# A change to a kernel

A Trainium2 kernel in raw Bass. Each change is traced through the code before it is run; then its result is given, and at the end why.

## The inputs

From the reference program:

~~~python
D_MODEL = 1024
BATCH = 1
SEQ = 256
DEPTH = 2
CHUNK = 64
Q_BLOCK = 128
NORM_EPS = 1e-6
NEG_INF = -1e30
N_EVEN = (DEPTH + 1) // 2
N_ODD = DEPTH // 2
RWKV_HEAD_DIM = 64
RWKV_WIDTH = D_MODEL // 2
RWKV_HEADS = RWKV_WIDTH // RWKV_HEAD_DIM
DECAY_LORA = 64
ICLR_LORA = 64
GATE_LORA = 160
RWKV_GN_EPS = 1e-5 * RWKV_HEAD_DIM
RWKV_SPLITS = (RWKV_WIDTH, 2 * RWKV_WIDTH, 3 * RWKV_WIDTH,
               3 * RWKV_WIDTH + DECAY_LORA, 3 * RWKV_WIDTH + DECAY_LORA + ICLR_LORA)
RWKV_COLS = 3 * RWKV_WIDTH + DECAY_LORA + ICLR_LORA + GATE_LORA
S5_WIDTH = D_MODEL - RWKV_WIDTH
S5_GROUP = 16
S5_GROUPS = S5_WIDTH // S5_GROUP
S5_STATE = 64
S5_DT_MIN = 1e-3
S5_DT_MAX = 1e-1
IN_COLS = RWKV_COLS + S5_WIDTH
MIX_WIDTH = RWKV_WIDTH + S5_WIDTH
DIFF_HEAD_DIM = 64
DIFF_V_DIM = 2 * DIFF_HEAD_DIM
DIFF_HEADS = D_MODEL // DIFF_V_DIM
DIFF_WIDTH = DIFF_HEADS * DIFF_V_DIM
MEM_LEN = 256
MEM_HEADS = 4
MEM_HEAD_DIM = D_MODEL // MEM_HEADS
D_FF = 2816
N_EXPERTS = 8
TOP_K = 2
def setup_inputs(seed=0):
    out = dict(first_inputs(seed))
    for name, value in second_inputs(seed + 1).items():
        if name != "x":
            out[name + "_2"] = value
    return out
def setup_inputs(seed=0):
    import zlib
    import numpy as np
    out = dict(_drawn_inputs(seed))
    spreads = {}
    factors = {'norm_xattn': 4.277,
     'norm_mem': 3.4,
     'xa_q_gain': 3.645,
     'xa_k_gain': 3.684,
     'rw_k_k': 7.463,
     's5_lam_re': 200.0,
     's5_b_glu': 2.719,
     'da_lam_q1': 25.817,
     'q_norm_2': 3.664,
     'conv_b_2': 5.832,
     'da_q_gain': 4.366,
     'da_k_gain': 4.727,
     'da_lam_k2': 4.632,
     'da_sub_gain': 4.121,
     'moe_b_router': 16.68}
    for name, (base, spread) in spreads.items():
        noise = np.random.default_rng([zlib.crc32(name.encode()), seed]).standard_normal(out[name].shape)
        drawn = base * np.exp(spread * noise) if base else spread * noise
        out[name] = jnp.asarray(drawn.astype(out[name].dtype))
    for name, factor in factors.items():
        out[name] = (out[name] * factor).astype(out[name].dtype)
    return out
~~~

## The kernel

This version passes the check below. Parts that the changes do not touch are left out, as marked.

~~~python
from contextlib import ExitStack
import numpy as np
import concourse.bass as bass
from concourse import mybir
F32 = mybir.dt.float32
F32R = mybir.dt.float32r
ALU = mybir.AluOpType
ACT = mybir.ActivationFunctionType
AX_X = mybir.AxisListType.X
P = 128
T = 256
TT = T // P
D = 1024
DT = D // P
EPS = 1e-6
LAMBDA_INIT = 0.8 - 0.6 * float(np.exp(-0.3))
RING = 7
CHUNK = 2048
D_FF = 2816
FT = D_FF // P
N_EXPERTS = 8
D_FE = 3584
ET = D_FE // P
# ... lines 24 to 29 left out
def const_arrays():
# ... lines 31 to 49 left out
    rows = [strict, upto, strict, -upto]
# ... lines 51 to 55 left out
    half = 16
# ... lines 57 to 75 left out
        self.sem, self.base, self.total = sem, 0, 0
    def tick(self, n=1):
        self.total += n
        return n
    def at(self, n):
        return self.base + n
class Chunk:
    def __init__(self, slot, use, src, dst, pos):
        self.slot, self.use, self.src, self.dst, self.pos = slot, use, src, dst, pos
        self.release = None
def build(nc, ins, out, stop):
    with ExitStack() as ctx:
# ... lines 88 to 90 left out
        def sig(name):
            if name not in signals:
                signals[name] = Signal(ctx.enter_context(nc.semaphore(name)))
# ... lines 94 to 99 stand in the diff
        ones = sb("ones", P)
        half_ones = sb("half_ones", P)
# ... lines 102 to 105 left out
        bank = [ctx.enter_context(nc.psum_tensor(f"bank{i}", [P, 512], F32)) for i in range(8)]
        EPS_COL, ZERO_COL, GN_COL, RS_COL, NLAM, ONE_COL, HALFPI = range(7)
        used = [0]
        def take(*shape):
            n = int(np.prod(shape))
            v = scratch[:, used[0]:used[0] + n]
            used[0] += n
            assert used[0] <= SCRATCH, used[0]
            names = " ".join(f"a{k}" for k in range(len(shape)))
            if len(shape) == 1:
                return v
            return v.rearrange(f"p ({names}) -> p {names}", **{f"a{k}": shape[k] for k in range(len(shape))})
        def take_parts(name, *shape):
            used[0] += -used[0] % 8
            start = used[0]
            take(*shape)
            return nc.alloc_sbuf_tensor_at(name, [P, *shape], F32R, offset=scratch_at + 4 * start)
        def release(mark=0):
            used[0] = mark
        fence = sig("fence")
        tiles_done = sig("tiles_done")
        landed = [sig(f"landed{i}") for i in range(RING)]
        phases = [0]
        block = ctx.enter_context(nc.Block())
        def end_phase():
            phases[0] += 1
            n = 4 * phases[0]
            for body in (block.tensor, block.vector, block.scalar, block.gpsimd):
                @body
                def _(eng):
                    eng.drain().then_inc(fence.sem, 1)
                    eng.wait_ge(fence.sem, n)
# ... lines 138 to 155 left out
        def need(pe, c):
            pe.wait_ge(landed[c.slot].sem, 16 * (c.use + 1))
# ... lines 158 to 161 left out
        def ordered(eng, s, ins_):
            ins_.then_inc(s.sem, s.tick())
            eng.wait_ge(s.sem, s.total)
# ... lines 165 to 167 left out
        at = [0]
# ... lines 169 to 198 left out
        at[0] = 2 * P
# ... lines 200 to 216 left out
        NORM_AT = OP_AT - 5 * T - 8
# ... lines 218 to 223 left out
        x_col = scratch[:, NORM_AT + 2 * T:NORM_AT + 2 * T + 8]
# ... lines 225 to 229 left out
        class Weights:
# ... lines 231 to 235 left out
            def add(self, chunks):
                first = len(self.chunks)
# ... lines 238 to 267 left out
        x_summed, x_rooted, h_new = sig("x_summed"), sig("x_rooted"), sig("h_new")
# ... lines 269 to 274 left out
        def tile3(pe, c, a, x, ready=None):
# ... lines 276 to 286 left out
        def rows3(pe, c, t, x, ready=None):
# ... lines 288 to 327 left out
        def sum_x(pe, full=True, rows=False):
            pe.wait_ge(x_gathered.sem, flow["gathered"])
            if full:
                mm = pe.matmul(bank[7][:, 0:T], ones[:], x_sum, start=True, stop=True)
            for t in range(TT if rows else 0):
                mm = pe.matmul(bank[7][:, T + 2 * t:T + 2 * t + 2], x_sum[:, t * P:(t + 1) * P], ones[:, 0:2], start=True,
                               stop=True)
            mm.then_inc(x_summed.sem, x_summed.tick())
        def root_x(act, full=True, rows=False):
            act.preload_act_table_set(LN_EXP)
            act.wait_ge(x_summed.sem, x_summed.at(1))
            ends = []
            if full:
                ends.append((x_log, bank[7][:, 0:T], x_root))
            if rows:
                ends.append((x_col[:, 4:8], bank[7][:, T:T + 4], x_col[:, 0:4]))
            for log, src, _ in ends:
                i_ = act.activation(log, src, ACT.Ln, scale=1.0 / D, bias=misc[:, EPS_COL:EPS_COL + 1])
                i_.then_inc(act_own.sem, act_own.tick())
            act.wait_ge(act_own.sem, act_own.total)
            for n, (log, _, dst) in enumerate(ends):
                i_ = act.activation(dst, log, ACT.Exp, scale=-0.5)
            i_.then_inc(x_rooted.sem, x_rooted.tick())
        def out_and_carry(c0, ready, gain, plain=False):
# ... lines 352 to 782 left out
        def up_and_down(xp, acts, c0, free, ready, after=None, wide=False):
# ... lines 784 to 847 left out
            act.wait_ge(sig("multiplied").sem, sig("multiplied").at(i + 1))
            act.activation(acts[:, 0, i], prod[:, i % 2], ACT.Copy).then_inc(sig("acts_hi").sem, sig("acts_hi").tick())
# ... lines 850 to 877 left out
                act.wait_ge(sig("bias_boarded").sem, 16)
                act.dma_start(board_rows, board[None].to_broadcast([P, 6, 384]))\
                   .then_inc(sig("bias_boarded").sem, sig("bias_boarded").tick(16))
# ... lines 881 to 927 left out
        def load_const(dst, name, where=None):
            s_ = sig("consts_in")
# ... lines 930 to 932 left out
        def diff_mixer(plan_):
# ... lines 934 to 940 left out
            lam_ready, summed_lam, consts_in = sig("lam_ready"), sig("summed_lam"), sig("consts_in")
# ... lines 942 to 944 left out
            ready, first, marks = x_ready(), tile_no[0], []
# ... lines 946 to 998 left out
            def _(dve):
# ... lines 1000 to 1003 left out
                dve.wait_ge(x_rooted.sem, x_rooted.at(1))
# ... lines 1005 to 1066 left out
        def enter(gain, first_chunk):
            rebase()
            @block.scalar
            def _(act):
                weights.upper(act, first_chunk)
                for n in range(DT):
                    carry_hi(act, n, gain, False)
# ... lines 1074 to 1079 stand in the diff
                for n in range(DT):
                    carry_lo(dve, n, gain, False)
# ... lines 1082 to 1084 left out
        def gather_y(y, wait, lead=None):
# ... lines 1086 to 1111 left out
            def _(act):
# ... lines 1113 to 1115 left out
                act.activation(x_root, x_log, ACT.Exp, scale=-0.5).then_inc(x_rooted.sem, x_rooted.tick())
        def out_to_y(c0, ready, y):
            rebase()
            marks, first = [], tile_no[0]
# ... lines 1120 to 1124 left out
            def _(dve):
                for n in range(DT):
                    dve.wait_ge(tiles_done.sem, marks[n])
                    dve.tensor_copy(y[:, n], bank[(first + n) % 4][:, 0:T]).then_inc(evicted.sem, evicted.tick())
                    if n % 2 and n < DT - 1:
                        weights.lower(dve, c0 + n // 2 + SPLITS)
            gather_y(y, lambda act, n: act.wait_ge(evicted.sem, first + n + 1),
# ... lines 1132 to 1141 left out
        def add_y(y, root, post, after):
            added, scaled = sig("h_added"), sig("y_scaled")
            @block.vector
            def _(dve):
                dve.wait_ge(x_rooted.sem, root)
                for n in range(DT + 2):
                    if n < DT:
                        dve.scalar_tensor_tensor(out=y[:, n], in0=y[:, n], scalar=post(n), in1=x_root, op0=ALU.mult,
                                                 op1=ALU.mult).then_inc(scaled.sem, scaled.tick())
# ... lines 1151 to 1156 left out
        def add_and_carry(y, post, gain, left):
            root = x_rooted.total
            rebase()
            added = sig("h_added")
# ... lines 1161 to 1172 left out
        def add_and_norm(y, post, gain, c0, left, xf):
# ... lines 1174 to 1176 left out
            added = sig("h_added")
# ... lines 1178 to 1213 left out
        def hybrid_chunks(l):
            w = ins["w_in_2"][l]
            def of(*starts):
                first = None
                for a in starts:
                    n = weights.add(col_chunks(w, (a, a + 256)))
                    first = n if first is None else first
# ... lines 1221 to 1231 left out
        def hybrid(l, plan_, wide):
# ... lines 1233 to 1246 left out
            root, gates = take(2, T), take(4, TT, 6)
            z, az, lz, lf = (gates[:, i] for i in range(4))
            release(0)
            consts_in, cleared = sig("consts_in"), sig("cleared")
# ... lines 1251 to 1447 left out
                dve.wait_ge(sig("bias_boarded").sem, 48)
# ... lines 1449 to 1933 left out
                def o(i_):
                    ordered(dve, dve_own, i_)
# ... lines 1936 to 2045 left out
        def rwkv(y, v0, mixed, late, plan_):
            kept, room, zone, (r, k, v, lo), lw, om, w = mixed
            memg, v_last = late
            H, CH = 8, T // P
# ... lines 2050 to 2177 left out
                def o(i_):
                    ordered(dve, dve_own, i_)
# ... lines 2180 to 2250 left out
            def _(pe):
# ... lines 2252 to 2337 left out
                for cc in range(CH):
# ... lines 2339 to 2359 left out
                    for hd in range(H):
                        j, s, rows = hd // 2, slice(hd * 64, hd * 64 + 64), rows_of_head(hd)
# ... lines 2362 to 2525 left out
        def moe():
            rebase()
# ... lines 2528 to 2539 stand in the diff
            x, row_l = x_plain, take(E)
            assert used[0] <= NORM_AT
            consts_in = sig("consts_in")
# ... lines 2543 to 2574 stand in the diff
                for t in range(TT):
                    mm = pe.matmul(bank[0][:, 0:E], ones[:], pick[:, t], start=t == 0, stop=t == TT - 1)
                mm.then_inc(placed.sem, placed.tick())
# ... lines 2578 to 2594 stand in the diff
            def _(dve):
                def o(i_):
                    ordered(dve, dve_own, i_)
                def wide(v_):
                    return v_[:, :, None].to_broadcast([P, TT, E])
                def first_of(hit, src, dst):
                    o(dve.tensor_tensor(eq, src, wide(hit), ALU.is_equal))
# ... lines 2602 to 2607 stand in the diff
                for t in range(TT):
                    o(dve.scalar_tensor_tensor(out=lg[:, t], in0=bank[4 + t][:, 0:E], scalar=x_col[:, 2 * t:2 * t + 1],
# ... lines 2610 to 2616 left out
                dve.tensor_tensor(pick, one, two, ALU.add).then_inc(chosen.sem, chosen.tick())
                dve.wait_ge(chosen.sem, chosen.at(2))
                o(dve.tensor_scalar(top[:, 4], top[:, 3], 1.0, None, ALU.add))
                o(dve.reciprocal(top[:, 5], top[:, 4]))
                o(dve.tensor_tensor(top[:, 6], top[:, 3], top[:, 5], ALU.mult))
# ... lines 2622 to 2627 stand in the diff
                o(dve.tensor_scalar(count, bank[0][:, 0:E], float(CROWD), None, ALU.is_gt))
                o(dve.tensor_reduce(crowd[:, 1:2], count, AX_X, ALU.max))
# ... lines 2630 to 2644 stand in the diff
            use0 = list(slot_use)
            srcs = []
# ... lines 2647 to 2649 left out
            NB = D_FE // 512
# ... lines 2651 to 2654 left out
            for k in range(0, ET, 2):
                srcs.append(lambda e, k=k: wd[:, e, k:k + 2, :])
            NC = len(srcs)
            UP = 4 * NB
# ... lines 2659 to 2666 stand in the diff
                sig(n) for n in ("moe_gated", "moe_multiplied", "moe_acts_turned", "moe_acts_hi", "moe_acts_lo", "moe_y_copied",
                                 "moe_back", "moe_added"))
# ... lines 2669 to 2677 stand in the diff
            def chunk_in(eng, e, m, next_=0):
                s_ = m % RING
                eng.wait_ge(landed[s_].sem, e * (16 * per_slot) + 16 * (use0[s_] + m // RING + 1 + next_ * per_slot))
# ... lines 2681 to 2709 stand in the diff
                    for t in range(TT):
# ... lines 2711 to 2717 stand in the diff
                    for q in range(2):
                        m = i // 4 * 4 + 2 * q
# ... lines 2720 to 2726 left out
                wait(pe, g_gate_out, e, 1)
# ... lines 2728 to 2747 left out
            def expert_copies(act, e):
                for m in range(DT):
                    wait(act, g_gathered, e, m + 1)
                    act.activation(xg[:, m, 0:T], bank[4 + m % 4][:, 0:T], ACT.Copy).then_inc(g_fetched.sem, 1)
                wait(act, g_gate_in, e, 1)
                act.activation(gt[:, 0:TT], bank[4][:, 0:TT * T].rearrange("p (a b) -> p a b", b=T), ACT.Copy)\
                   .then_inc(g_gate_out.sem, 1)
                for i in range(ET):
# ... lines 2756 to 2758 left out
                    act.activation(sg[:, i % 2, 0:T], bank[2 * i % 4][:, 0:T], ACT.Silu).then_inc(g_gated.sem, 1)
                wait(act, g_done, e, 2 * ET + ET // 2)
                for s_ in range(TT):
                    for half in range(2):
                        last_ = act.activation(ye[:, s_, half * 512:(half + 1) * 512], bank[4 + 2 * s_ + half][:, :],
# ... lines 2764 to 2770 stand in the diff
                    dve.tensor_tensor(acts[:, i, 0:T], bank[2 * i % 4 + 1][:, 0:T], sg[:, i % 2, 0:T], ALU.mult)\
                       .then_inc(g_multiplied.sem, 1)
                    if i % 4 == 3:
                        dve.sem_inc(weights_lo.sem, 4)
                for i in range(ET // 2):
                    wait(dve, g_done, e, 2 * ET + i + 1)
                    dve.sem_inc(weights_lo.sem, 1)
                wait(dve, g_gate_in, e, 1)
# ... lines 2779 to 2784 left out
            def slot(m, odd):
                return (m + NC * odd) % AHEAD
# ... lines 2787 to 2804 stand in the diff
                def turn(e, i):
                    wait(pe, multiplied, e, i + 1)
                    if i == 1:
                        wait(pe, gate_out, e, 1)
                    if i >= 2:
                        wait(pe, acts_lo, e, i - 1)
                    for q in range(4):
# ... lines 2812 to 2818 stand in the diff
                                wait(pe, multiplied, e, b - 1)
                            for half in range(2):
                                m = 4 * b + 2 * which + half
                                wait(pe, weights_lo, e, m + 1)
                                w = tops(m, odd)
                                for kk in range(4):
                                    k = 4 * half + kk
# ... lines 2826 to 2843 stand in the diff
                    for i in range(ET // 2):
                        m = UP + i
                        wait(pe, weights_lo, e, m + 1)
                        wait(pe, acts_lo, e, i // 2 + 1)
                        w = tops(m, odd)
                        for kk in range(2):
                            k = 2 * i + kk
                            for half in range(2):
                                mm = three(pe, bank[4 + half][:, :], [acts_parts[:, c_, k] for c_ in range(2)],
                                           [v_[:, kk, half * 512:(half + 1) * 512] for v_ in w], k == 0, k == ET - 1)
                        mm.then_inc(done.sem, 1)
                        if i == 0:
# ... lines 2856 to 2864 stand in the diff
                def upper(e, m, odd, next_=0):
# ... lines 2866 to 2879 stand in the diff
                    for m in range(NC):
                        wait(act, done, e, m + 1)
                        if m < UP and m % 4 == 1:
# ... lines 2883 to 2900 stand in the diff
                            j = turned_[m]
                            wait(act, acts_turned, e, j + 1)
                            act.activation(acts_parts[:, 0, 4 * j:4 * j + 4],
# ... lines 2904 to 2929 stand in the diff
                    for m in range(NC):
                        if m < UP and m % 4 == 3:
                            b = m // 4
                            wait(dve, done, e, m + 1)
# ... lines 2934 to 2948 stand in the diff
                        turned_ = {10 + 4 * i: i for i in range(5)}
                        turned_.update({29: 5, 31: 6})
                        if m in turned_:
                            j = turned_[m]
                            wait(dve, acts_hi, e, j + 1)
                            dve.tensor_tensor(acts_parts[:, 1, 4 * j:4 * j + 4],
                                              bank[6 + j % 2][:, :].rearrange("p (a b) -> p a b", b=P),
# ... lines 2956 to 3012 stand in the diff
            pos[0] += E * NC
# ... lines 3014 to 3016 left out
        board_rows = nc.dram_tensor("bias_rows", (P, 6, 384), F32, kind="Internal").ap()
        setup()
        k0, v0, p_ = layer0_mixer()
        ready = cross_attention(0, {"q": p_["q0"]}, (k0, v0))
        out_and_carry(p_["o0"], ready, lambda n: colv("norm_ffn", 1, n))
        swiglu(p_, lambda n: colv("norm_mix", 1, DT + n))
        ready = diff_mixer(p_)
        out_and_carry(p_["da_o"], ready, lambda n: colv("norm_xattn", 1, DT + n))
        ready = cross_attention(1, {"q": p_["q1"], "k": p_["kv1"], "v": p_["kv1"] + 4})
# ... lines 3026 to 3041 left out
        def _(sp):
            last = [(None, None)] * RING
            for c in plan:
# ... lines 3045 to 3047 left out
                if last[c.slot][0] is not None:
                    sp.wait_ge(*last[c.slot])
                sp.dma_start(c.dst, c.src).then_inc(landed[c.slot].sem, 16)
# ... lines 3051 to 3073 left out
~~~

## The check

Each version is built for the chip and then run in the instruction-level simulator with its race detector on. The run must end, and the outputs must be finite and agree with the reference within bounds. A version can fail by a data race, a semaphore race, a deadlock, NaN or inf, wrong values, a read of memory that it has not written, or a refusal by the build. The simulator fills memory that was never written with NaN and refuses most reads of bytes that still belong to an earlier tile. The race detector takes semaphore waits and drains, with what follows from them, as order. Queue order serves between TensorE's matmuls and transposes, except in the row-tile case below; on another engine it does not order a compute instruction's write after an earlier compute instruction's read, whatever the distance. It also counts as data races, when nothing orders them, two engines on one PSUM bank and 32-partition quadrant, reads included; two matmuls from different row tiles of one tiling mode into one bank and quadrant; and two Pool instructions in which different Q7 cores both read or both write the same 16 partitions, the cores being counted from each operand's start partition. A wait on an engine's compute instruction covers its earlier compute instructions. Most reads of SBUF or PSUM bytes last written under another tensor's name are refused, padding included.

## Change 1, to the kernel above

~~~diff
--- before.py
+++ after.py
@@ -94,6 +94,7 @@
             return signals[name]
         h = sb("h", DT, T)
         memn = sb("memn", DT, T)
+        memn_at = nc.sbuf_base - 4 * DT * T
         ring = sb("ring", RING, CHUNK)
         col = sb("col", 5 * P)
         ident = sb("ident", P)
@@ -1074,6 +1075,9 @@
                     carry_square(act, n)
                 for c in range(1, SPLITS):
                     weights.upper(act, first_chunk + c)
+                act.wait_ge(sig("bias_boarded").sem, 32)
+                act.dma_start(memn[:, 0:6], bass.AP(board_rows.tensor, P - 1, [[6 * 384 - 1, P], [384, 6], [1, T]]))\
+                   .then_inc(sig("bias_boarded").sem, sig("bias_boarded").tick(16))
             @block.vector
             def _(dve):
                 weights.lower(dve, first_chunk)
@@ -2528,12 +2532,16 @@
             release(0)
             E = N_EXPERTS
             mark = used[0]
-            xt = take(TT, D)
+            xt_parts = [take_parts("xt_hi", TT, D),
+                        nc.alloc_sbuf_tensor_at("xt_lo", [P, TT, D], F32R, offset=memn_at)]
+            minus = take_parts("minus", P)
             slots, before = take(T), take(P)
             wr, lg, row_b = take(DT, E), take(TT, E), take(E)
             eq, one, two, two_l = (take(TT, E) for _ in range(4))
             pick_, gates_, place_ = take(TT, E + 1), take(TT, E + 1), take(TT, E + 1)
             pick, gates, place = (v_[:, :, 0:E] for v_ in (pick_, gates_, place_))
+            scaled_gates = take(TT, E + 1)
+            choice, share = take(TT, 2), take(2)
             count, crowd = take(E), take(E)
             top = take(8, TT)
             routing = used[0]
@@ -2543,32 +2551,32 @@
             ready = x_ready()
             @block.gpsimd
             def _(pool):
-                for v_ in (pick_, gates_, place_):
+                for v_ in (pick_, gates_, place_, scaled_gates):
                     pool.memset(v_[:, :, E:E + 1], 0.0)
             load_const(slots, "c_slots")
             load_const(before, "c_before")
             load_const(wr, "router_view")
             load_const(row_b[0:1], "moe_b_router")
             turned, copied, routed, chosen, placed = (sig(n) for n in ("turned", "copied", "routed", "chosen", "placed"))
+            rested = sig("scaled")
             @block.tensor
             def _(pe):
-                pe.wait_ge(consts_in.sem, consts_in.total)
-                pe.matmul(bank[6][:, 0:E], ones[0:1, :], row_b[0:1, :], start=True, stop=True)
-                for t in range(TT):
-                    for k in range(DT):
-                        if t == 0:
-                            pe.wait_ge(*ready(k))
-                        mm = pe.matmul(bank[4 + t][:, 0:E], x[:, k, t * P:(t + 1) * P], wr[:, k], start=k == 0,
-                                       stop=k == DT - 1)
-                    mm.then_inc(routed.sem, routed.tick())
-                sum_x(pe, full=False, rows=True)
+                pe.wait_ge(*ready(DT - 1))
                 for n in range(4):
                     t, half = divmod(n, 2)
                     for m in range(4):
                         mm = pe.transpose(bank[n][:, m * P:(m + 1) * P], x[:, 4 * half + m, t * P:(t + 1) * P], ident[:])
                     mm.then_inc(turned.sem, turned.tick())
+                pe.wait_ge(consts_in.sem, consts_in.total)
+                pe.matmul(bank[6][:, 0:E], ones[0:1, :], row_b[0:1, :], start=True, stop=True)
+                for t in range(TT):
+                    for k in range(DT):
+                        mm = pe.matmul(bank[4 + t][:, 0:E], x[:, k, t * P:(t + 1) * P], wr[:, k], start=k == 0,
+                                       stop=k == DT - 1)
+                    mm.then_inc(routed.sem, routed.tick())
+                sum_x(pe, full=False, rows=True)
                 pe.wait_ge(chosen.sem, chosen.at(1))
-                pe.wait_ge(copied.sem, copied.at(4))
+                pe.wait_ge(rested.sem, rested.at(4))
                 pe.matmul(bank[6][:, 0:E], before, pick[:, 0], start=True, stop=True)
                 pe.matmul(bank[7][:, 0:E], ones[:], pick[:, 0], start=True, stop=False)
                 pe.matmul(bank[7][:, 0:E], before, pick[:, 1], start=False, stop=True)
@@ -2578,17 +2586,12 @@
             @block.scalar
             def _(act):
                 act.wait_ge(consts_in.sem, consts_in.total)
-                act.wait_ge(sig("bias_boarded").sem, 32)
-                act.dma_start(memn[:, 0:6], bass.AP(board_rows.tensor, P - 1, [[6 * 384 - 1, P], [384, 6], [1, T]]))\
-                   .then_inc(sig("bias_boarded").sem, sig("bias_boarded").tick(16))
-                root_x(act, full=False, rows=True)
-                act.wait_ge(x_rooted.sem, x_rooted.at(1))
                 for n in range(4):
                     t, half = divmod(n, 2)
                     act.wait_ge(turned.sem, turned.at(n + 1))
-                    act.activation(xt[:, t, half * 512:(half + 1) * 512], bank[n][:, :], ACT.Copy,
-                                   scale=x_col[:, 2 * t:2 * t + 1])\
+                    act.activation(xt_parts[0][:, t, half * 512:(half + 1) * 512], bank[n][:, :], ACT.Copy)\
                        .then_inc(copied.sem, copied.tick())
+                root_x(act, full=False, rows=True)
                 act.wait_ge(chosen.sem, chosen.at(1))
                 act.activation(top[:, 3], top[:, 2], ACT.Exp).then_inc(chosen.sem, chosen.tick())
             @block.vector
@@ -2602,6 +2605,13 @@
                     for t in range(TT):
                         o(dve.tensor_tensor_scan(two_l[:, t], ones[:, 0:E], eq[:, t], 0.0, ALU.mult, ALU.add))
                     o(dve.scalar_tensor_tensor(out=dst, in0=two_l, scalar=1.0, in1=eq, op0=ALU.is_le, op1=ALU.mult))
+                dve.tensor_scalar(minus[:], ident[:], -1.0, None, ALU.mult)
+                for n in range(4):
+                    t, half = divmod(n, 2)
+                    c_ = slice(half * 512, (half + 1) * 512)
+                    dve.wait_ge(copied.sem, copied.at(n + 1))
+                    dve.tensor_tensor(xt_parts[1][:, t, c_], bank[n][:, :], xt_parts[0][:, t, c_].bitcast(F32), ALU.subtract)\
+                       .then_inc(rested.sem, rested.tick())
                 dve.wait_ge(routed.sem, routed.at(TT))
                 o(dve.tensor_copy(row_l, bank[6][:, 0:E]))
                 dve.wait_ge(x_rooted.sem, x_rooted.at(1))
@@ -2622,6 +2632,9 @@
                 o(dve.tensor_tensor(gates, one, wide(top[:, 5]), ALU.mult))
                 o(dve.tensor_tensor(two, two, wide(top[:, 6]), ALU.mult))
                 o(dve.tensor_tensor(gates, gates, two, ALU.add))
+                rows_root = x_col[:, 0:4].rearrange("p (t two) -> p t two", two=2)[:, :, 0:1]
+                o(dve.tensor_tensor(scaled_gates[:, :, 0:E], gates, rows_root.to_broadcast([P, TT, E]), ALU.mult))
+                dve.tensor_copy(choice[:, :, 1:2], rows_root)
                 dve.wait_ge(placed.sem, placed.at(1))
                 for t in range(TT):
                     dve.tensor_copy(place[:, t], bank[6 + t][:, 0:E])
@@ -2630,15 +2643,26 @@
                 dve.tensor_copy(crowd[:, 0:1].bitcast(mybir.dt.int32), crowd[:, 1:2])
             end_phase()
             release(routing)
-            to_slot, to_token = take(TT, T), take(TT, T)
-            gt, sg, ye = take(TT, T), take(2, 512), take(TT, D)
+            to_slot = take_parts("to_slot", TT, T)
+            gt_at = used[0]
+            gt = take(TT, T)
+            release(gt_at)
+            from_slot = take_parts("from_slot", T)
+            release(gt_at + TT * T)
+            sg, prod = take(2, 512), take(2, 512)
+            ye_at = used[0]
+            ye = take(TT, D)
+            release(ye_at)
+            ye_parts = take_parts("ye_parts", 2, D)
             both = used[0]
             xg, acts = take(DT, T), take(ET, T)
             release(both)
             xg_parts = take_parts("xg_parts", 2, DT, P)
             acts_parts = take_parts("acts_parts", 2, ET, P)
-            prod = ye[:, 1].rearrange("p (a b) -> p a b", a=2)
             AHEAD = 4
+            rooms = used[0]
+            scaled_slot, to_token = take(TT, T), take(TT, T)
+            release(rooms)
             weight_hi = take_parts("weight_hi", AHEAD, CHUNK)
             weight_lo = take_parts("weight_lo", AHEAD, CHUNK)
             pos[0] += -pos[0] % RING
@@ -2659,8 +2683,8 @@
             assert NC % RING == 0
             per_slot = NC // RING
             views = [ring[:, m % RING, :].rearrange("p (a b) -> p a b", a=4 if m < UP else 2) for m in range(NC)]
-            slots_made, one_hot, weights_hi, weights_lo = (
-                sig(n) for n in ("moe_slots_made", "moe_one_hot", "moe_weights_hi", "moe_weights_lo"))
+            one_hot, weights_hi, weights_lo, y_left, y_rest = (
+                sig(n) for n in ("moe_one_hot", "moe_weights_hi", "moe_weights_lo", "moe_y_left", "moe_y_rest"))
             gathered, fetched, tokens_lo, gate_in, gate_out, done = (
                 sig(n) for n in ("moe_gathered", "moe_fetched", "moe_tokens_lo", "moe_gate_turned", "moe_gate_copied", "moe_done"))
             gated, multiplied, acts_turned, acts_hi, acts_lo, y_out, back, added = (
@@ -2669,9 +2693,9 @@
             g_ready, g_gathered, g_fetched, g_gate_in, g_gate_out, g_gated, g_multiplied, g_done, g_y_out, g_back, g_added = (
                 sig("any_" + n) for n in ("ready", "gathered", "fetched", "gate_turned", "gate_copied", "gated", "multiplied",
                                           "done", "y_copied", "back", "added"))
-            per = {weights_hi: NC, weights_lo: NC, gathered: 8, fetched: 8, tokens_lo: 8, gate_in: 1, gate_out: 1, done: NC,
-                   gated: NB, multiplied: NB, acts_turned: NB, acts_hi: NB, acts_lo: NB, y_out: 1, back: 4, added: 4,
-                   one_hot: 1, slots_made: 2, g_ready: 1, g_gathered: 8, g_fetched: 8, g_gate_in: 1, g_gate_out: 1, g_gated: ET,
+            per = {weights_hi: NC, weights_lo: NC, gathered: 4, fetched: 3, tokens_lo: 2, gate_in: 1, gate_out: 1, done: NC,
+                   gated: NB, multiplied: NB, acts_turned: NB, acts_hi: NB, acts_lo: NB, y_out: 2, y_left: 2, y_rest: 2,
+                   back: 4, added: 4, one_hot: 1, g_ready: 1, g_gathered: 8, g_fetched: 8, g_gate_in: 1, g_gate_out: 1, g_gated: ET,
                    g_multiplied: ET, g_done: 2 * ET + ET // 2, g_y_out: 1, g_back: 4, g_added: 4}
             def wait(eng, s_, e, n):
                 eng.wait_ge(s_.sem, e * per[s_] + (s_.base + n))
@@ -2681,29 +2705,31 @@
             def crowded(eng):
                 return eng.value_load(crowd[0:1, 0:1].bitcast(mybir.dt.int32), min_val=0, max_val=1)
             def experts(eng, body):
-                body(0, 0, True, False)
-                with eng.Fori(0, (E - 2) // 2) as pair:
-                    body(pair * 2 + 1, 1, False, False)
-                    body(pair * 2 + 2, 0, False, False)
-                body(E - 1, 1, False, True)
+                for e in range(E):
+                    body(e, e % 2, e == 0, e == E - 1)
             def make_slots(dve, e, ahead):
                 for t in range(TT):
                     dve.tensor_scalar(to_slot[:, t], slots, place_[:, t, bass.ds(e + ahead, 1)],
-                                      pick_[:, t, bass.ds(e + ahead, 1)], ALU.is_equal, ALU.mult)\
-                       .then_inc(slots_made.sem, 1)
-                wait(dve, slots_made, e, 2 + 2 * ahead)
-                for t in range(TT):
-                    i_ = dve.tensor_scalar(to_token[:, t], to_slot[:, t], gates_[:, t, bass.ds(e + ahead, 1)], None,
+                                      pick_[:, t, bass.ds(e + ahead, 1)], ALU.is_equal, ALU.mult)
+                    i_ = dve.tensor_scalar(choice[:, t, 0:1], ones[:, 0:1], scaled_gates[:, t, bass.ds(e + ahead, 1)], None,
                                            ALU.mult)
                 i_.then_inc(one_hot.sem, 1)
+            def all_slots(dve, e):
+                wait(dve, one_hot, e, 1)
+                for t in range(TT):
+                    dve.tensor_scalar(scaled_slot[:, t], to_slot[:, t].bitcast(F32), choice[:, t, 1:2], None, ALU.mult)
+                    i_ = dve.tensor_scalar(to_token[:, t], to_slot[:, t].bitcast(F32), gates_[:, t, bass.ds(e, 1)], None,
+                                           ALU.mult)
+                i_.then_inc(g_ready.sem, 1)
             def expert_products(pe, e):
-                wait(pe, one_hot, e, 1)
+                wait(pe, g_ready, e, 1)
                 for m in range(DT):
                     if m >= 4:
                         wait(pe, g_fetched, e, m - 3)
                     for t in range(TT):
-                        mm = pe.matmul(bank[4 + m % 4][:, 0:T], xt[:, t, m * P:(m + 1) * P], to_slot[:, t, 0:T],
-                                       start=t == 0, stop=t == TT - 1)
+                        for c_ in range(2):
+                            mm = pe.matmul(bank[4 + m % 4][:, 0:T], xt_parts[c_][:, t, m * P:(m + 1) * P].bitcast(F32),
+                                           scaled_slot[:, t], start=t == 0 and c_ == 0, stop=t == TT - 1 and c_ == 1)
                     mm.then_inc(g_gathered.sem, 1)
                 wait(pe, g_fetched, e, DT)
                 for s_ in range(TT):
@@ -2711,7 +2737,6 @@
                         mm = pe.transpose(bank[4][:, s_ * T + t * P:s_ * T + (t + 1) * P],
                                           to_token[:, t, s_ * P:(s_ + 1) * P], ident[:])
                 mm.then_inc(g_gate_in.sem, 1)
-                wait(pe, g_ready, e, 1)
                 for i in range(ET):
                     if i >= 2:
                         wait(pe, g_multiplied, e, i - 1)
@@ -2764,7 +2789,7 @@
                                                ACT.Copy)
                 last_.then_inc(g_y_out.sem, 1)
             def expert_gates(dve, e):
-                dve.sem_inc(g_ready.sem, 1)
+                all_slots(dve, e)
                 for i in range(ET):
                     wait(dve, g_done, e, 2 * i + 2)
                     wait(dve, g_gated, e, i + 1)
@@ -2787,18 +2812,27 @@
             def tops(m, odd):
                 return [v_[:, slot(m, odd)].rearrange("p (a b) -> p a b", a=4 if m < UP else 2) for v_ in (weight_hi, weight_lo)]
             def gather(pe):
-                for half in range(2):
-                    for q in range(4):
-                        m = 4 * half + q
-                        for t in range(TT):
-                            mm = pe.matmul(bank[half][:, q * P:(q + 1) * P], xt[:, t, m * P:(m + 1) * P], to_slot[:, t, 0:P],
-                                           start=t == 0, stop=t == TT - 1)
-                    mm.then_inc(gathered.sem, 4)
+                for t in range(TT):
+                    pe.matmul(bank[7][:, 0:2], to_slot[:, t, 0:P].bitcast(F32), choice[:, t], start=t == 0, stop=t == TT - 1)
+                for c_ in range(2):
+                    for half in range(2):
+                        for q in range(4):
+                            m = 4 * half + q
+                            for t in range(TT):
+                                mm = pe.matmul(bank[2 * c_ + half][:, q * P:(q + 1) * P], xt_parts[c_][:, t, m * P:(m + 1) * P],
+                                               to_slot[:, t, 0:P], start=t == 0, stop=t == TT - 1)
+                        mm.then_inc(gathered.sem, 1)
             def to_tokens(pe, b, dst):
                 for q in range(2):
-                    mm = pe.matmul(dst[:, q * T:(q + 1) * T], ye[:, 0, (2 * b + q) * P:(2 * b + q + 1) * P], gt[:, 0],
-                                   start=True, stop=True)
+                    for c_ in range(2):
+                        mm = pe.matmul(dst[:, q * T:(q + 1) * T], ye_parts[:, c_, (2 * b + q) * P:(2 * b + q + 1) * P],
+                                       from_slot[:], start=c_ == 0, stop=c_ == 1)
                 mm.then_inc(back.sem, 1)
+            def leave(pe, e):
+                for half in range(2):
+                    wait(pe, y_out, e, half + 1)
+                    pe.matmul(bank[4 + half][:, :], minus[:], ye_parts[:, 0, half * 512:(half + 1) * 512], start=False,
+                              stop=True, skip_group_check=True).then_inc(y_left.sem, 1)
             def pe_fast(pe):
                 wait(pe, one_hot, 0, 1)
                 gather(pe)
@@ -2812,7 +2846,8 @@
                         mm = pe.transpose(bank[6 + i % 2][:, q * P:(q + 1) * P], prod[:, i % 2, q * P:(q + 1) * P], ident[:])
                     mm.then_inc(acts_turned.sem, 1)
                 def body(e, odd, first, last):
-                    wait(pe, tokens_lo, e, 8)
+                    wait(pe, tokens_lo, e, 2)
+                    wait(pe, fetched, e, 3)
                     for b in range(NB):
                         for which in range(2):
                             if b >= 2 and which == 0:
@@ -2826,18 +2861,17 @@
                                     mm = three(pe, bank[(2 * b + which) % 4][:, :], [xg_parts[:, c_, k] for c_ in range(2)],
                                                [v_[:, kk] for v_ in w], k == 0, k == DT - 1)
                                 mm.then_inc(done.sem, 1)
-                            if b == 0 and not first:
-                                wait(pe, y_out, e, 0)
-                                for g_ in range(2 * which, 2 * which + 2):
-                                    if g_ >= 2:
-                                        wait(pe, added, e, g_ - 5)
-                                    to_tokens(pe, g_, bank[6 + g_ % 2][:, :])
+                            if b == 0 and which == 0 and not first:
+                                leave(pe, e - 1)
+                        if b == 0 and not first:
+                            wait(pe, y_rest, e - 1, 2)
+                            for g_ in range(4):
+                                to_tokens(pe, g_, bank[(6, 7, 4, 5)[g_]][:, :])
                         if b == 1:
                             if not first:
                                 wait(pe, added, e, 0)
-                            wait(pe, one_hot, e, 1)
                             for t in range(TT):
-                                mm = pe.transpose(bank[7][:, t * P:(t + 1) * P], to_token[:, t, 0:P], ident[:])
+                                mm = pe.transpose(bank[7][:, t * P:(t + 1) * P], to_slot[:, t, 0:P].bitcast(F32), ident[:])
                             mm.then_inc(gate_in.sem, 1)
                         if b:
                             turn(e, b - 1)
@@ -2856,9 +2890,11 @@
                             turn(e, NB - 1)
                         if i == 5 and not last:
                             wait(pe, one_hot, e, 2)
+                            wait(pe, acts_lo, e, NB - 1)
                             gather(pe)
                 experts(pe, body)
-                wait(pe, y_out, E, 0)
+                leave(pe, E - 1)
+                wait(pe, y_rest, E - 1, 2)
                 for b in range(4):
                     to_tokens(pe, b, bank[b][:, :])
             def act_fast(act):
@@ -2866,14 +2902,21 @@
                     chunk_in(act, e, m, next_)
                     act.activation(weight_hi[:, slot(m, odd + next_)], ring[:, m % RING], ACT.Copy)\
                        .then_inc(weights_hi.sem, 1)
-                def tokens_in(e, ahead):
+                def tokens_in(e):
                     for half in range(2):
-                        wait(act, gathered, e, 8 * ahead + 4 * half + 4)
+                        wait(act, gathered, e, half + 1)
+                        if half == 0:
+                            act.activation(share, bank[7][:, 0:2], ACT.Copy).then_inc(fetched.sem, 1)
                         act.activation(xg_parts[:, 0, 4 * half:4 * half + 4],
                                        bank[half][:, :].rearrange("p (a b) -> p a b", b=P), ACT.Copy)\
-                           .then_inc(fetched.sem, 4)
+                           .then_inc(fetched.sem, 1)
+                def rest_of_y(e):
+                    for half in range(2):
+                        wait(act, y_left, e, half + 1)
+                        act.activation(ye_parts[:, 1, half * 512:(half + 1) * 512], bank[4 + half][:, :], ACT.Copy)\
+                           .then_inc(y_rest.sem, 1)
                 upper(0, 0, 0)
-                tokens_in(0, 0)
+                tokens_in(0)
                 for m in range(1, AHEAD):
                     upper(0, m, 0)
                 def body(e, odd, first, last):
@@ -2883,18 +2926,23 @@
                             b = m // 4
                             if b >= 2:
                                 wait(act, multiplied, e, b - 1)
-                            act.activation(sg[:, b % 2], bank[2 * b % 4][:, :], ACT.Silu).then_inc(gated.sem, 1)
-                        if m == NC - 1:
-                            for half in range(2):
-                                i_ = act.activation(ye[:, 0, half * 512:(half + 1) * 512], bank[4 + half][:, :], ACT.Copy)
-                            i_.then_inc(y_out.sem, 1)
+                            if b == 0:
+                                wait(act, fetched, e, 3)
+                            act.activation(sg[:, b % 2], bank[2 * b % 4][:, :], ACT.Silu, scale=share[:, 1:2])\
+                               .then_inc(gated.sem, 1)
+                        if m == 2 and not first:
+                            rest_of_y(e - 1)
                         if m + AHEAD < NC:
                             upper(e, m + AHEAD, odd)
                         elif not last:
                             upper(e, m + AHEAD - NC, odd, 1)
+                        if m == NC - 1:
+                            for half in range(2):
+                                act.activation(ye_parts[:, 0, half * 512:(half + 1) * 512], bank[4 + half][:, :], ACT.Copy)\
+                                   .then_inc(y_out.sem, 1)
                         if m == 8:
                             wait(act, gate_in, e, 1)
-                            act.activation(gt[:, 0], bank[7][:, 0:T], ACT.Copy).then_inc(gate_out.sem, 1)
+                            act.activation(from_slot[:], bank[7][:, 0:T], ACT.Copy).then_inc(gate_out.sem, 1)
                         turned_ = {9 + 4 * i: i for i in range(5)}
                         turned_.update({28: 5, 30: 6})
                         if m in turned_:
@@ -2904,26 +2952,26 @@
                                            bank[6 + j % 2][:, :].rearrange("p (a b) -> p a b", b=P), ACT.Copy)\
                                .then_inc(acts_hi.sem, 1)
                         if m == UP + 6 and not last:
-                            tokens_in(e, 1)
+                            tokens_in(e + 1)
                 experts(act, body)
+                rest_of_y(E - 1)
             def dve_fast(dve):
                 def lower(e, m, odd, next_=0):
                     wait(dve, weights_hi, e, m + 1 + next_ * NC)
                     at_ = slot(m, odd + next_)
                     dve.tensor_tensor(weight_lo[:, at_], ring[:, m % RING], weight_hi[:, at_].bitcast(F32), ALU.subtract)\
                        .then_inc(weights_lo.sem, 1)
-                def tokens_rest(e, ahead):
+                def tokens_rest(e):
                     for half in range(2):
-                        wait(dve, fetched, e, 8 * ahead + 4 * half + 4)
-                        fs = slice(4 * half, 4 * half + 4)
-                        dve.tensor_tensor(xg_parts[:, 1, fs], bank[half][:, :].rearrange("p (a b) -> p a b", b=P),
-                                          xg_parts[:, 0, fs].bitcast(F32), ALU.subtract).then_inc(tokens_lo.sem, 4)
+                        wait(dve, gathered, e, half + 3)
+                        dve.tensor_copy(xg_parts[:, 1, 4 * half:4 * half + 4],
+                                        bank[2 + half][:, :].rearrange("p (a b) -> p a b", b=P)).then_inc(tokens_lo.sem, 1)
                 def add_back(e, g_, src, n):
                     wait(dve, back, e, n)
                     dve.tensor_tensor(h[:, 2 * g_:2 * g_ + 2], src.rearrange("p (a b) -> p a b", a=2),
                                       h[:, 2 * g_:2 * g_ + 2], ALU.add).then_inc(added.sem, 1)
                 lower(0, 0, 0)
-                tokens_rest(0, 0)
+                tokens_rest(0)
                 for m in range(1, AHEAD):
                     lower(0, m, 0)
                 def body(e, odd, first, last):
@@ -2934,15 +2982,16 @@
                             wait(dve, gated, e, b + 1)
                             if b >= 2:
                                 wait(dve, acts_turned, e, b - 1)
-                            dve.tensor_tensor(prod[:, b % 2], bank[(2 * b + 1) % 4][:, :], sg[:, b % 2], ALU.mult)\
+                            dve.scalar_tensor_tensor(out=prod[:, b % 2], in0=bank[(2 * b + 1) % 4][:, :], scalar=share[:, 0:1],
+                                                     in1=sg[:, b % 2], op0=ALU.mult, op1=ALU.mult)\
                                .then_inc(multiplied.sem, 1)
+                        if m in (4, 5) and not first:
+                            for g_ in range(2 * m - 8, 2 * m - 6):
+                                add_back(e, g_, bank[(6, 7, 4, 5)[g_]][:, :], g_ - 3)
                         if m + AHEAD < NC:
                             lower(e, m + AHEAD, odd)
                         elif not last:
                             lower(e, m + AHEAD - NC, odd, 1)
-                        if m in (2, 4) and not first:
-                            for g_ in range(m - 2, m):
-                                add_back(e, g_, bank[6 + g_ % 2][:, :], g_ - 3)
                         if m == 9 and not last:
                             wait(dve, gate_in, e, 1)
                             make_slots(dve, e, 1)
@@ -2956,57 +3005,48 @@
                                               acts_parts[:, 0, 4 * j:4 * j + 4].bitcast(F32), ALU.subtract)\
                                .then_inc(acts_lo.sem, 1)
                         if m == UP + 7 and not last:
-                            tokens_rest(e, 1)
+                            tokens_rest(e + 1)
                 experts(dve, body)
                 for b in range(4):
                     add_back(E, b, bank[b][:, :], b - 3)
             @block.tensor
             def _(pe):
                 many = crowded(pe)
-                with pe.If(many == 1):
+                with pe.If(many == 0):
+                    pe_fast(pe)
+                with pe.Else():
                     with pe.Fori(0, E) as e:
                         expert_products(pe, e)
-                with pe.Else():
-                    pe_fast(pe)
             @block.scalar
             def _(act):
                 many = crowded(act)
-                with act.If(many == 1):
+                with act.If(many == 0):
+                    act_fast(act)
+                with act.Else():
                     with act.Fori(0, E) as e:
                         expert_copies(act, e)
-                with act.Else():
-                    act_fast(act)
             @block.vector
             def _(dve):
                 make_slots(dve, 0, 0)
                 many = crowded(dve)
-                with dve.If(many == 1):
+                with dve.If(many == 0):
+                    dve_fast(dve)
+                with dve.Else():
                     with dve.Fori(0, E) as e:
                         expert_gates(dve, e)
-                with dve.Else():
-                    dve_fast(dve)
             for s_, n in per.items():
-                s_.tick((E + (s_ in (slots_made, one_hot))) * n)
+                s_.tick((E + (s_ is one_hot)) * n)
             free_base = weights_lo.base
-            def load(sp, e, m, freed, value):
-                if value is not None:
-                    sp.wait_ge(freed, value)
-                sp.dma_start(views[m], srcs[m](e)).then_inc(landed[m % RING].sem, 16)
             def loads(sp, last):
-                split = weights_lo.sem
-                for m in range(RING):
-                    load(sp, 0, m, *last[m])
-                with sp.Fori(2, E + 1) as count:
-                    e = count - 2
-                    for m in range(RING, NC):
-                        ahead = m + (m == UP - 1)
-                        load(sp, e, m, split, None if m == UP else e * NC + (free_base + ahead - RING + 1))
-                    for m in range(RING):
-                        load(sp, e + 1, m, split, e * NC + (free_base + NC - RING + m + 1))
-                for m in range(RING, NC):
-                    load(sp, E - 1, m, split, (E - 1) * NC + free_base + m - RING + 1)
+                for n in range(E * NC):
+                    e, m = divmod(n, NC)
+                    if n >= RING:
+                        sp.wait_ge(weights_lo.sem, free_base + n - RING + 1)
+                    elif last[m][0] is not None:
+                        sp.wait_ge(*last[m])
+                    sp.dma_start(views[m], srcs[m](e)).then_inc(landed[m % RING].sem, 16)
                 for m in range(NC - RING, NC):
-                    last[m % RING] = (split, (E - 1) * NC + free_base + m + 1)
+                    last[m % RING] = (weights_lo.sem, free_base + (E - 1) * NC + m + 1)
             plan.append(loads)
             for s_ in range(RING):
                 slot_use[s_] += E * per_slot
~~~

### Trace

1. Hunks in order.
 - `memn_at` records the address of `memn`.
 - `enter` gains the bias DMA into `memn[:, 0:6]`, on `bias_boarded`.
 - Routing: `xt` splits into `xt_hi` (scratch) and `xt_lo` (on `memn`). `minus`, `scaled_gates`, `choice` and `share` are new. The PE transposes come first (banks 0-3), `rested` is added, and `root_x` follows the copies.
 - Expert buffers: `from_slot` over `gt`, own `prod`, `ye_parts` over `ye`, and `scaled_slot`/`to_token` over `weight_hi`.
 - Signals and `per`: gathered 4, fetched 3, tokens_lo 2, y_out/y_left/y_rest 2.
 - Expert loops are unrolled. `all_slots` feeds the crowded path, and `gather` also writes banks 7, 2 and 3.
 - `leave`, `rest_of_y`, `to_tokens` on banks 6, 7, 4, 5, scaled Silu and product, inverted `If`, flat `loads`.

2. Does `xt_lo` fit on `memn`? `memn` holds 4·8·256 = 8192 bytes, and `[P, 2, 1024]` is 8192 bytes. DVE writes all four halves as `xt_lo` before PE reads them, behind `end_phase`. The bias DMA later rewrites `memn` under its own name, and hybrid's `wait_ge(..., 48)` remains. The last `xt_lo` read is the gather for expert 7, at i == 5 of body 6. ACT then waits on later `done` values before it reaches `enter`, so the DMA is ordered after it. In the crowded path ACT waits on `g_done`. The call site of `enter` is left out.

3. Space: routing grows by 128 + 18 + 4 + 2 = 152 words. After `routing`, the old sizes were 512+512+512+1024+2048 = 4608 words before `both`, and the new are 512+512+1024+1024+2048 = 5120. Growth is 664 words, 2656 bytes. `both` adds 2048+7168 = 9216 and the weights 16384. With about 2816 words below, that is near 33536 words, 134144 bytes. `SCRATCH` and several `sb` sizes are left out, so the total cannot be closed. h, memn, ring, col, ident, ones and half_ones are 77824 bytes, about 211968 in sum against roughly 212992 usable. This stays a real risk of a build refusal.

4. Routing banks: ACT copies bank n after `turned` n+1, and DVE subtracts after `copied` n+1. ACT and DVE are therefore never on one bank together. PE waits `rested.at(4)` before bank 0 is rewritten by the count. DVE writes `minus` with no wait. It is in scratch, whose earlier users are unseen, but DVE's preceding work evicts the preceding products. `rows_root` reads `x_col` after DVE's `x_rooted.at(1)` wait. `choice[:, :, 1:2]` and `scaled_gates` precede the fence. The zero column of `scaled_gates` comes from Pool, also before the fence.

5. Values: rows are gathered unscaled. `share[:, 1]` is the slot's root and `share[:, 0]` is gate times root. Silu takes scale root, and the product takes gate times root on the up half. The down projection is linear, so the gate lands once. `from_slot` is the transposed one-hot without a gate, which matches. The residual of x goes through banks 2 and 3 into part 1.

6. Gather and fetch counts: `gathered` reaches 4e+1, 4e+2 for the hi halves and 4e+3, 4e+4 for the lo halves. ACT waits half+1 and DVE half+3. `fetched` is 3: share plus two halves. Body e waits `fetched` 3 and `tokens_lo` 2 before banks 0-3 are reused, and bank 7 is covered too. The next gather at i == 5 writes bank 7. `wait(pe, acts_lo, e, NB - 1)` = 6 covers j = 5, the last reader of bank 7, and j = 6 is in bank 6. Banks 0-3 are free after `turn(e, 6)`, which waits `multiplied` 7.

7. Can `share` be overwritten while DVE reads it? ACT rewrites it at m = 34 after `done` 35, which PE reaches after `multiplied` 7. New reads follow `fetched` 3 on ACT and `gated` on DVE. Closed. `choice` and `to_slot` are rewritten at DVE m = 9 after `gate_in`, later than the gather and the transposes on PE's queue.

8. `leave`: ACT copies bank 4 as `ye_parts[:, 0]`, `y_out` +1, then bank 5. PE waits half+1 before adding -I·hi with start=False. The Trainium skill's PSUM page says a matmul without `first_mm` adds where the bit is set. The down group starts with k == 0 over all 512 columns, and nothing else starts in banks 4 or 5 in between, so the bits are set. The bank then holds y - hi. `y_left` lets ACT read it, and `y_rest` 2 gates `to_tokens` into banks 4 and 5.

9. Deadlock in body 1: PE does chunks 0 and 1, giving done 43 for which 0's first half. It then waits `y_out`, which ACT issued at m = 41 of body 0 after `upper` of chunk 3. That chunk's ring slot is freed by lows already made. ACT at m = 2 waits done 45, which PE gives from which 1 with chunks 2 and 3 present. ACT then makes `y_rest`, PE runs `to_tokens`, and DVE adds at m = 4 and 5. PE's b == 1 needs chunks 4-7, lowered at DVE m = 0..3, before those adds. No cycle. `back` is 4e+g-3 at the add, matching g+1 increments from 4(e-1).

10. Banks 6 and 7 for `to_tokens`: readers of turns 5 and 6 are covered by `acts_lo` 7, awaited at i = 12. `wait(pe, added, e, 0)` = 4e precedes the transposes into bank 7, and `gate_out` precedes turn 1. The final `to_tokens` calls, after `experts(pe, body)`, use banks 0-3, free since `multiplied` 7. `from_slot` is rewritten after `gate_in`, behind the previous `to_tokens`.

11. Loads: n < 7 uses `last[m]`. Afterwards the wait is `free_base + n - 6`. The first is n = 7, waiting for one low, and the last is n = 335, waiting for 329 of 336. In the crowded path the increments are 28 + 14 = 42 per expert and four chunks are needed at once, within a ring of 7. `one_hot` ticks 9 there as before. The crowded branch alone uses `scaled_slot` and `to_token`, so `weight_hi` names do not mix.

12. Operands: `minus`, `ye_parts`, `from_slot` and `to_slot` are all F32R where paired. The `to_slot` transposes and the `choice` product bitcast `to_slot` to F32, and `ident` and `choice` are F32 already. `share` scalars lie in SBUF in F32. These are legal.

13. The riskiest new access is `leave` adding into banks 4 and 5, closed by `wait(pe, y_out, e, half + 1)` and `y_left`. The open points are unseen: the scratch limit, the site of `enter`, and who last used the bytes of `minus`. The forecast is that the version passes, with a build refusal for space as the main alternative.

Verdict before the run: it passes the check (chance of passing: 74 in 100).

### Result

The version passed the check. It also gave the right result on a Trainium2 chip.

## Why change 1 passed

A near version failed with a data race:

~~~text
PsumBankConflict: PSUM bank conflict (core 0): Activation READ(bank7) and the earlier PE WRITE(bank7) both use PSUM bank 7, partitions 0-31, and nothing orders them: the earlier instruction is PE instruction #4943 and engine Activation is only synchronized with PE instructions through #4941.
Prior Instruction I-9626 :  PE Matmult out=[dt.float32@bank7_set:[[512, 128], [1, 2]]] in=[dt.float32@scratch_set+2786:[[33600, 128], [1, 2]], dt.float32@to_slot_9596_set+256:[[512, 128], [1, 128]]] start_tensor_calc=False stop_tensor_calc=True tile_size=(128, 128) tile_position=(0, 0) 
[cut]
~~~

From that version to this one:

~~~diff
--- before.py
+++ after.py
@@ -2718,5 +2718,5 @@
                 wait(dve, one_hot, e, 1)
                 for t in range(TT):
-                    dve.tensor_scalar(scaled_slot[:, t], to_slot[:, t].bitcast(F32), x_col[:, 2 * t:2 * t + 1], None, ALU.mult)
+                    dve.tensor_scalar(scaled_slot[:, t], to_slot[:, t].bitcast(F32), choice[:, t, 1:2], None, ALU.mult)
                     i_ = dve.tensor_scalar(to_token[:, t], to_slot[:, t].bitcast(F32), gates_[:, t, bass.ds(e, 1)], None,
                                            ALU.mult)
@@ -2813,4 +2813,6 @@
                 return [v_[:, slot(m, odd)].rearrange("p (a b) -> p a b", a=4 if m < UP else 2) for v_ in (weight_hi, weight_lo)]
             def gather(pe):
+                for t in range(TT):
+                    pe.matmul(bank[7][:, 0:2], to_slot[:, t, 0:P].bitcast(F32), choice[:, t], start=t == 0, stop=t == TT - 1)
                 for c_ in range(2):
                     for half in range(2):
@@ -2820,8 +2822,4 @@
                                 mm = pe.matmul(bank[2 * c_ + half][:, q * P:(q + 1) * P], xt_parts[c_][:, t, m * P:(m + 1) * P],
                                                to_slot[:, t, 0:P], start=t == 0, stop=t == TT - 1)
-                        if c_ == 0 and half == 0:
-                            for t in range(TT):
-                                pe.matmul(bank[7][:, 0:2], to_slot[:, t, 0:P].bitcast(F32), choice[:, t], start=t == 0,
-                                          stop=t == TT - 1)
                         mm.then_inc(gathered.sem, 1)
             def to_tokens(pe, b, dst):
~~~

The most fragile new access is ACT's read of bank 7 in `tokens_in`: `act.activation(share, bank[7][:, 0:2], ACT.Copy)` after only `wait(act, gathered, e, half + 1)` with half 0. That count comes from `mm.then_inc(gathered.sem, 1)`, attached to the last bank 0 matmul of the hi part. Here `gather` issues its two `choice` matmuls into bank 7 first. The increment's instruction therefore follows them, and the stated check holds that a wait on an engine's compute instruction covers its earlier compute instructions. The Trainium skill's TensorE page agrees: matmuls start and complete in program order.

The near version issued the two `choice` matmuls after that bank 0 group. `mm` still named the bank 0 matmul, because their result was not assigned, so the increment did not cover them. The message fits exactly: the `[1, 2]` write to bank 7 with `stop_tensor_calc=True` is PE instruction #4943, the t = 1 matmul, while Activation is synchronized only through #4941, two instructions earlier. The rule on the bank conflict comes from the check and the message. The other edit of the near version, `x_col` to `choice` in `all_slots`, has no part in this message, and what it would do alone is not run.

The trace in hindsight. The forecast was right. Step 6 came nearest to the deciding place, but tested bank 7 only for reuse by PE and for `fetched` 3. It never asked whether `gathered` at 4e+1 covers the two `choice` matmuls that ACT's `share` copy reads, and step 13 named `leave` as the riskiest access instead. Steps 2, 3 and 4 rested partly on left-out lines: the call site of `enter`, `SCRATCH`, and the earlier users of the bytes of `minus`. The message prints a scratch row of 33600 words, above the near 33536 of step 3, and the pass settles the space doubt. The clean run also settles, for the checker, the doubts about `minus` and `enter`.

To carry over. When a matmul whose result another engine reads is added to a group that shares one semaphore, check that it is issued no later than the instruction that carries the increment, since an increment attached to a saved `mm` does not cover matmuls issued after it.
